# A change to a kernel

A Trainium2 kernel in Tile. Each change is traced through the code before it is run; then its result is given, and at the end why.

## The inputs

From the reference program:

~~~python
D_MODEL = 2048
BATCH = 1
SEQ = 256
DEPTH = 1
RET_HEADS = 8
RET_QK_DIM = 128
RET_V_DIM = 256
RET_CHUNK = 128
RET_ROPE_BASE = 10000.0
SWA_Q_HEADS = 32
SWA_KV_HEADS = 8
SWA_HEAD_DIM = 64
SWA_WINDOW = 128
SWA_BLOCK = 128
D_FF = 5632
NORM_EPS = 1e-6
NEG_INF = -1e30
RET_QK_W = RET_HEADS * RET_QK_DIM
RET_V_W = RET_HEADS * RET_V_DIM
SWA_Q_W = SWA_Q_HEADS * SWA_HEAD_DIM
SWA_KV_W = SWA_KV_HEADS * SWA_HEAD_DIM
IN_SIZES = [RET_QK_W, RET_QK_W, RET_V_W, RET_V_W, SWA_Q_W, SWA_KV_W, SWA_KV_W, D_MODEL, D_MODEL]
IN_WIDTH = sum(IN_SIZES)
IN_SPLITS = [int(v) for v in np.cumsum(IN_SIZES)[:-1]]
N_MOD = 9
kernel_name = 'hybrid_retention_swa_macaron_adaln'
_drawn_inputs = setup_inputs
def setup_inputs(seed: int = 0) -> dict:
    key = jax.random.key(seed)
    ks = jax.random.split(key, 18)
    f32 = jnp.float32
    D = D_MODEL
    def nrm(k, shape, scale):
        return jax.random.normal(k, shape, f32) * scale
    return {
        'x': nrm(ks[0], (BATCH, SEQ, D), 1.0),
        'c': nrm(ks[1], (BATCH, D), 1.0),
        'w_ada': nrm(ks[2], (DEPTH, D, N_MOD * D), 0.5 * D ** -0.5),
        'b_ada': nrm(ks[3], (DEPTH, N_MOD * D), 0.01),
        'norm_ffn1': 1.0 + nrm(ks[4], (DEPTH, D), 0.02),
        'w_ffn1_gu': nrm(ks[5], (DEPTH, D, 2 * D_FF), D ** -0.5),
        'w_ffn1_down': nrm(ks[6], (DEPTH, D_FF, D), D_FF ** -0.5),
        'norm_mix': 1.0 + nrm(ks[7], (DEPTH, D), 0.02),
        'w_in': nrm(ks[8], (DEPTH, D, IN_WIDTH), D ** -0.5),
        'w_ret_branch': nrm(ks[9], (DEPTH, RET_V_W, D), RET_V_W ** -0.5),
        'w_swa_branch': nrm(ks[10], (DEPTH, SWA_Q_W, D), SWA_Q_W ** -0.5),
        'w_out': nrm(ks[11], (DEPTH, D, D), D ** -0.5),
        'sinks': nrm(ks[12], (DEPTH, SWA_Q_HEADS), 1.0),
        'norm_ffn2': 1.0 + nrm(ks[13], (DEPTH, D), 0.02),
        'w_ffn2_gu': nrm(ks[14], (DEPTH, D, 2 * D_FF), D ** -0.5),
        'w_ffn2_down': nrm(ks[15], (DEPTH, D_FF, D), D_FF ** -0.5),
        'norm_final': 1.0 + nrm(ks[16], (D,), 0.02),
    }
def setup_inputs(seed=0):
    import zlib
    import numpy as np
    out = dict(_drawn_inputs(seed))
    spreads = {}
    factors = {'b_ada': 6.85,
     'norm_ffn1': 8.0,
     'norm_mix': 8.0,
     'sinks': 64.0,
     'norm_ffn2': 21.86,
     'norm_final': 8.57}
    for name, (base, spread) in spreads.items():
        noise = np.random.default_rng([zlib.crc32(name.encode()), seed]).standard_normal(out[name].shape)
        drawn = base * np.exp(spread * noise) if base else spread * noise
        out[name] = __import__('jax').numpy.asarray(drawn.astype(out[name].dtype))
    for name, factor in factors.items():
        out[name] = (out[name] * factor).astype(out[name].dtype)
    return out
~~~

## The kernel

This version passes the check below. Parts that the changes do not touch are left out, as marked.

~~~python
from contextlib import ExitStack
import numpy as np
import concourse.bass as bass
import concourse.tile as tile
from concourse import mybir
from concourse._compat import with_exitstack
F32 = mybir.dt.float32
F32R = mybir.dt.float32r
U16 = mybir.dt.uint16
AF = mybir.ActivationFunctionType
ALU = mybir.AluOpType
AX = mybir.AxisListType
PSUM = bass.MemoryType.PSUM
P = 128
S = 256
D = 2048
DFF = 5632
NT = S // P
KD = D // P
KF = DFF // P
CH = 512
KB = 4
EPS = 1e-6
RAWS = 4
EARLY = 8
RH, RDK, RDV = 8, 128, 256
QH, KVH, HD = 32, 8, 64
O_RQ, O_RK, O_RV, O_RG = 0, 1024, 2048, 4096
O_SQ, O_SK, O_SV, O_GR, O_GS = 6144, 8192, 8704, 9216, 11264
C_ID = 0
C_COS = C_ID + P
C_SIN = C_COS + NT * 64
C_MASK = C_SIN + NT * 64
C_DEC = C_MASK + 3 * P
C_END = C_DEC + RH * 2 * P
# ... lines 36 to 44 left out
    before = np.where(i[None, :] > i[:, None], 0.0, -1e30).astype(f)
# ... lines 46 to 89 left out
):
# ... lines 91 to 93 left out
    one = ctx.enter_context(tc.tile_pool(name="one", bufs=1))
    raws = ctx.enter_context(tc.tile_pool(name="raws", bufs=RAWS))
    wsp = ctx.enter_context(tc.tile_pool(name="wsp", bufs=3))
    asp = ctx.enter_context(tc.tile_pool(name="asp", bufs=2))
    slots = ctx.enter_context(tc.tile_pool(name="slots", bufs=4))
    tmp = ctx.enter_context(tc.tile_pool(name="tmp", bufs=5))
    flat = ctx.enter_context(tc.tile_pool(name="flat", bufs=3))
    back = ctx.enter_context(tc.tile_pool(name="back", bufs=4))
    two = ctx.enter_context(tc.tile_pool(name="two", bufs=2))
    psa = ctx.enter_context(tc.tile_pool(name="psa", bufs=4, space=PSUM))
    psm = ctx.enter_context(tc.tile_pool(name="psm", bufs=2, space=PSUM))
    psd = ctx.enter_context(tc.tile_pool(name="psd", bufs=2, space=PSUM))
    HALF = -0.5
    uid = [0]
    def nm(s):
        uid[0] += 1
        return f"{s}_{uid[0]}"
    def acc_bank():
        return psa.tile([P, CH], F32, tag="acc", name=nm("pa"))
    def bank():
        return psm.tile([P, CH], F32, tag="ps", name=nm("ps"))
    def side_bank():
        return psd.tile([P, CH], F32, tag="pd", name=nm("pd"))
    def t512():
        return tmp.tile([P, CH], F32, tag="t512", name=nm("t"))
    def a512():
        return t512()
    def slot():
        return slots.tile([P, KD * S], F32, tag="slot", name=nm("slot"))
    def small(n, tag):
        return two.tile([P, n], F32, tag=tag, name=nm(tag))
    small_c = one.tile([P, C_DEC], F32, tag="small_c", name="small_c")
    ident = small_c[:, C_ID : C_ID + P]
    c_row = one.tile([P, D], F32, tag="row", name="c_row")[0:1, :]
# ... lines 128 to 130 left out
    def small_loads():
        nc.scalar.dma_start(ident, consts[:, C_ID : C_ID + P])
        nc.scalar.dma_start(rows[:, P : 2 * P], b_rows[:P])
        nc.scalar.dma_start(rows[:KD, :P], norm_ffn1[0].rearrange("(k p) -> k p", p=P))
        for i, src in enumerate((norm_mix, norm_ffn2)):
            nc.gpsimd.dma_start(
                rows[i * KD : (i + 1) * KD, 3 * P :], src[0].rearrange("(k p) -> k p", p=P)
            )
        nc.gpsimd.dma_start(rows[: 9 * KD - P, 2 * P : 3 * P], b_rows[P:])
    x_sb = one.tile([P, NT, D], F32, tag="x", name="x_sb")
    eps = one.tile([P, 1], F32, tag="eps", name="eps")
# ... lines 142 to 144 left out
    sink_b = one.tile([P, QH], F32, tag="sink", name="sink_b")
    cact = one.tile([P, D], F32, tag="cact", name="cact")
    def spread(j):
        pt = acc_bank()
        nc.tensor.matmul(pt, ones, c_row[:, j * CH : (j + 1) * CH], start=True, stop=True)
        nc.scalar.activation(cact[:, j * CH : (j + 1) * CH], pt, AF.Silu)
    gains = one.tile([P, 3, KD], F32, tag="gains", name="gains")
    bcols = one.tile([P, 9, KD], F32, tag="bcols", name="bcols")
    all_b = bcols.rearrange("p m k -> p (m k)")
    def columns_first():
        pt = bank()
        nc.tensor.transpose(pt[:, :KD], rows[:KD, :P], ident[:KD, :KD])
        nc.tensor.transpose(pt[:, P : 2 * P], rows[:, P : 2 * P], ident)
        nc.scalar.mul(gains[:, 0, :], pt[:, :KD], HALF)
        nc.scalar.copy(all_b[:, :P], pt[:, P : 2 * P])
    def columns_rest():
        pt = bank()
        n, at = 2 * KD, 9 * KD - P
        with tc.issue_after(newest[-1]):
            nc.tensor.transpose(pt[:, :n], rows[:n, 3 * P :], ident[:n, :n])
            nc.tensor.transpose(
                pt[:, P : P + at], rows[:at, 2 * P : 3 * P], ident[:at, :at]
            )
        nc.vector.tensor_copy(gains[:, 1:, :].rearrange("p g k -> p (g k)"), pt[:, :n])
        nc.vector.tensor_copy(all_b[:, P:], pt[:, P : P + at])
        for m in (4, 7):
            nc.vector.tensor_scalar_add(bcols[:, m, :], bcols[:, m, :], 1.0)
    modc = one.tile([P, 9, KD], F32, tag="modc", name="modc")
    AQ = 4
    def ada_load(m, k, w, loads=1):
        src = w_ada[(m * KD + k) * P : (m * KD + k + 1) * P, :]
        for i in range(loads):
            at = slice(i * D // loads, (i + 1) * D // loads)
            nc.sync.dma_start(w[:, at], src[:, at])
    def ada_pass(k, w, sums, q, passes=AQ):
        at = slice(q * D // passes, (q + 1) * D // passes)
        nc.vector.tensor_tensor_reduce(
            out=w[:, at],
            in0=w[:, at],
            in1=cact[:, at],
            scale=1.0,
            scalar=0.0,
            op0=ALU.mult,
            op1=ALU.add,
            accum_out=sums[:, k, q : q + 1],
        )
    def ada_sums():
        return two.tile([P, KD, AQ], F32, tag="sums", name=nm("sums"))
    def ada_end(m, ks, sums, i=None, passes=AQ):
        dest = modc[:, m, ks]
        if passes > 1:
            nc.vector.tensor_reduce(
                out=dest, in_=sums[:, ks, :passes], axis=AX.X, op=ALU.add
            )
            nc.vector.tensor_add(dest, dest, bcols[:, m, ks])
        else:
            nc.vector.tensor_add(dest, sums[:, ks, 0], bcols[:, m, ks])
        if i is not None:
            nc.vector.tensor_mul(dest, dest, gains[:, i, ks])
    def raw_row():
        raw = raws.tile([P, KB, CH], F32, tag="raw", name=nm("raw"))
        return raw.rearrange("p k n -> p (k n)")
    def two_rows(both=None):
        both = slot() if both is None else both
        turn = [both[:, :D], both[:, D:]]
        def place():
            turn.append(turn.pop(0))
            return turn[-1]
        return place
    def conditioning(outputs, place, behind):
        tiles = [(m, k) for m, _, _ in outputs for k in range(KD)]
        held = {}
# ... lines 217 to 221 left out
                    for i in range(step // AQ, min((step + pace["ahead"]) // AQ + 1, len(tiles))):
# ... lines 223 to 236 left out
    def gate_out(m, row):
        ps = bank()
        nc.tensor.transpose(ps[:KD, :P], modc[:, m, :], ident)
        flat = t512()[:KD, :P]
        nc.scalar.mul(flat, ps[:KD, :P], row)
        nc.gpsimd.dma_start(gate_d[m // 3].rearrange("(k p) -> k p", p=P), flat)
    def gate_row():
        return one.tile([P, D], F32, tag="row", name=nm("row"))
    gate_d = [tc.dram_tile([D], F32, name=f"gate_d{i}") for i in range(3)]
    def gate_load(row, m):
        return nc.gpsimd.dma_start(row, gate_d[m // 3][None, :].broadcast_to([P, D]))
    pace = {"steps": iter(()), "rate": 0.0, "due": 0.0, "behind": None}
    def set_pace(outputs, halves, place, ahead):
        assert next(pace["steps"], None) is None
        pace["steps"] = conditioning(outputs, place, pace["behind"])
        pace["rate"] = len(outputs) * KD * AQ / halves
        pace["due"] = 0.0
        pace["ahead"] = ahead
    def tick():
        pace["due"] += pace["rate"]
        while pace["due"] >= 1.0:
            pace["due"] -= 1.0
            next(pace["steps"], None)
    turns = []
    def turn_step():
        for one_turn in list(turns):
            if next(one_turn, turns) is turns:
                turns.remove(one_turn)
    def soon(one_turn):
        next(one_turn)
        turns.append(one_turn)
    side = []
    def step():
        while side:
            try:
                next(side[0])
                break
            except StopIteration:
                side.pop(0)
    def load(w, kb, c0):
        raw = raws.tile([P, KB, CH], F32, tag="raw", name=nm("raw"))
        nc.sync.dma_start(raw, w[c0 // CH, :, kb * KB : (kb + 1) * KB, :])
        return raw
    def products(banks, ah, al, wh, wl, starts, ends, halves=range(NT)):
        n = ah.shape[1]
        for j in range(n):
            first, last = starts and j == 0, ends and j == n - 1
            for t in halves:
                ts = slice(t * P, (t + 1) * P)
                ps = banks[t]
                nc.tensor.matmul(ps, ah[:, j, ts], wh[:, j, :], start=first, stop=False)
                nc.tensor.matmul(ps, al[:, j, ts], wh[:, j, :], start=False, stop=False)
                newest.append(
                    nc.tensor.matmul(
                        ps, ah[:, j, ts], wl[:, j, :], start=False, stop=last
                    ).ins
                )
                del newest[:-1]
    def split(pool, tag, src, n, hi_engine="act"):
        k = src.shape[1]
        hi = pool.tile([P, 2, n], F32R, tag=tag + "h", name=nm(tag + "h"))[:, :k, :]
        lo = pool.tile([P, 2, n], F32R, tag=tag + "l", name=nm(tag + "l"))[:, :k, :]
        cast.append(nc.scalar.copy(hi, src).ins)
        del cast[:-1]
        low.append(nc.vector.tensor_sub(lo, src, hi.bitcast(F32)).ins)
        del low[:-1]
        return hi, lo
    cast, low, newest = [], [], []
    def pair_tile():
        return asp.tile([P, 2, CH], F32, tag="a", name=nm("a"))
    class Held:
        def __init__(self):
            self.hi = one.tile([P, KD, S], F32R, tag="hh", name=nm("hh"))
            self.lo = one.tile([P, KD, S], F32R, tag="hl", name=nm("hl"))
        def pair(self, k2):
            return self.hi[:, 2 * k2 : 2 * k2 + 2, :], self.lo[:, 2 * k2 : 2 * k2 + 2, :]
    class Whole:
        def __init__(self, tiles):
            self.tiles = tiles
        def pair(self, k2, home=None):
            t = self.tiles[k2 * 2 // KD]
            j = (2 * k2) % KD
            v = t.rearrange("p (k s) -> p k s", s=S)[:, j : j + 2, :]
            if home is None:
                both = pair_tile()
                home = [both[:, i].bitcast(F32R) for i in range(2)]
            hi, lo = (one_half.rearrange("p (k s) -> p k s", k=2) for one_half in home)
            nc.scalar.copy(hi, v)
            nc.vector.tensor_sub(lo, v, hi.bitcast(F32))
            return hi, lo
    def gemm_part(act, w, col0s, banks, kb, KT, ahead=None):
        pairs = [act.pair(kb * 2 + h) for h in range(2)]
        for i, c0 in enumerate(col0s):
            raw = None if ahead else load(w, kb, c0)
            for h in range(2):
                if ahead:
                    wh, wl = ahead[h]
                else:
                    wh, wl = split(wsp, "w", raw[:, 2 * h : 2 * h + 2, :], CH)
                ah, al = pairs[h]
                products(
                    banks[i], ah, al, wh, wl, kb + h == 0, kb * KB + 2 * h + 2 == KT
                )
                tick()
            turn_step()
    def gemm(act, w, col0s, KT=KD, ahead=None):
        banks = [[acc_bank() for _ in range(NT)] for _ in col0s]
        for kb in range(KT // KB):
            gemm_part(act, w, col0s, banks, kb, KT, None if kb else ahead)
            step()
        return banks
    def home_tile():
        return slots.tile([P, 2, KD * P], F32R, tag="slot", name=nm("home"))
    def views_of(home):
        return [home[:, i].rearrange("p (k n) -> p k n", n=CH) for i in range(2)]
    def home_views():
        return views_of(home_tile())
    def at_first_use(make):
        made = []
        def get():
            if not made:
                made.append(make())
            return made[0]
        return get
    def weight(w, kb, c0, home=None):
        raw = load(w, kb, c0)
        def part(h):
            src = raw[:, 2 * h : 2 * h + 2, :]
            if home is None:
                return split(wsp, "w", src, CH)
            hi, lo = (home[i][:, 2 * h : 2 * h + 2, :] for i in range(2))
            nc.scalar.copy(hi, src)
            nc.vector.tensor_sub(lo, src, hi.bitcast(F32))
            return hi, lo
        return part
    def weight_by_parts(w, kb, c0, home=None):
        raw = load(w, kb, c0)
        made = {}
        def high(h):
            if home is None:
                made[h] = [
                    wsp.tile([P, 2, CH], F32R, tag=tag, name=nm(tag)) for tag in ("wh", "wl")
                ]
            else:
                views = home()
                made[h] = [view[:, 2 * h : 2 * h + 2, :] for view in views]
            nc.scalar.copy(made[h][0], raw[:, 2 * h : 2 * h + 2, :])
        def low(h):
            hi, lo = made[h]
            pace["behind"] = nc.vector.tensor_sub(
                lo, raw[:, 2 * h : 2 * h + 2, :], hi.bitcast(F32)
            )
        return high, low, made
    def transpose_to(dest, src_of, n, ps=None):
        ps = ps or bank()
        for j in range(n):
            nc.tensor.transpose(ps[:, j * P : (j + 1) * P], src_of(j), ident)
        nc.any.tensor_copy(dest, ps[:, : n * P])
    def words(t):
        return t.bitcast(U16).rearrange("p (n i) -> p n i", i=2)
    def turn_by_dma(dest, src, pool=flat, tag="flat"):
        held = {}
        def apart():
            planes = pool.tile([P, CH], F32, tag=tag, name=nm("flat"))
            planes = planes.bitcast(U16).rearrange("p (i n) -> p i n", i=2)
            with tc.issue_after(cast[-1]):
                for i in range(2):
                    nc.scalar.copy(planes[:, i, :], words(src)[:, :, i])
            held["planes"] = planes
        def turn():
            turned = back.tile([P, 2, KB, P], U16, tag="back", name=nm("back"))
            nc.sync.dma_start_transpose(
                turned.rearrange("p i k n -> p (i k) n"),
                held["planes"].rearrange("p i n -> p (i n)"),
            )
            held["turned"] = turned
        into = dest.bitcast(U16).rearrange("p k (s i) -> p k s i", i=2)
        def together():
            with tc.issue_after(cast[-1]):
                for i in range(2):
                    nc.scalar.copy(into[:, :, :, i], held["turned"][:, i])
        return apart, turn, together
    def rsqrt(v, n):
        r = small(n, f"rs{n}")
        q = small(n, f"rq{n}")
        nc.scalar.activation(r, v, AF.Sqrt)
        nc.vector.reciprocal(r, r)
        nc.vector.tensor_mul(q, r, r)
        nc.vector.tensor_mul(q, q, v)
        nc.vector.tensor_scalar(
            out=q, in0=q, scalar1=-0.5, scalar2=1.5, op0=ALU.mult, op1=ALU.add
        )
        nc.vector.tensor_mul(r, r, q)
        return r
    def flat_tile():
        return flat.tile([P, CH], F32, tag="flat", name=nm("flat"))
    def square_sum(dest, src, unread=side_bank):
        nc.scalar.activation(unread(), src, AF.Square, accum_out=dest)
    def root_table():
        nc.scalar.activation(small(1, "root"), eps, AF.Abs_reciprocal_sqrt)
    def mean_of_three(ssq, t):
        b = small(1, "base")
        nc.vector.tensor_reduce(
            out=b, in_=ssq[:, t * 4 : t * 4 + 3], axis=AX.X, op=ALU.add
        )
        nc.vector.tensor_scalar(
            out=b, in0=b, scalar1=1.0 / D, scalar2=EPS, op0=ALU.mult, op1=ALU.add
        )
        return b
    class Root:
        def __init__(self, ssq, t):
            self.base = mean_of_three(ssq, t)
            self.last = ssq[:, t * 4 + 3 : t * 4 + 4]
            self.r, self.v, self.q = (small(1, tag) for tag in ("rs1", "var", "rq1"))
        def root(self):
            nc.scalar.activation(
                self.r, self.last, AF.Abs_reciprocal_sqrt, bias=self.base, scale=1.0 / D
            )
        def mean(self):
            nc.vector.tensor_scalar(
                out=self.v, in0=self.last, scalar1=1.0 / D, scalar2=self.base,
                op0=ALU.mult, op1=ALU.add,
            )
        def near(self):
            nc.vector.scalar_tensor_tensor(
                out=self.q, in0=self.v, scalar=self.r, in1=self.r, op0=ALU.mult, op1=ALU.mult
            )
        def nearer(self):
            nc.vector.scalar_tensor_tensor(
                out=self.r, in0=self.q, scalar=-3.0, in1=self.r, op0=ALU.add, op1=ALU.mult
            )
        def all(self):
            for piece in (self.root, self.mean, self.near, self.nearer):
                piece()
            return self.r
    def modulated(h, k, src, m_shift):
        nc.scalar.activation(
            h, src, AF.Identity,
            bias=modc[:, m_shift, k : k + 1], scale=modc[:, m_shift + 1, k : k + 1],
        )
    def parts_of_h(held, k, h):
        h = h.rearrange("p (k s) -> p k s", s=S)
        nc.scalar.copy(held.hi[:, k : k + 2, :], h)
        nc.vector.tensor_sub(held.lo[:, k : k + 2, :], h, held.hi[:, k : k + 2, :].bitcast(F32))
    def add_gated(bank, t, c0, gate, ssq):
        y = t512()
        xs = x_sb[:, t, c0 : c0 + CH]
        nc.vector.tensor_mul(y, bank, gate[:, c0 : c0 + CH])
        nc.vector.tensor_add(xs, xs, y)
        ci = c0 // CH
        square_sum(ssq[:, t * 4 + ci : t * 4 + ci + 1], xs)
    def later(work, then=None, quick=False):
        (a0, t0, m0), (a1, t1, m1) = work
        order = [a0, a1, None, None, None, t0, t1, None, m0]
        for f in order[:7] + order[7 + quick :]:
            yield
            if f is not None:
                f()
        m1()
        if then is not None:
            then()
    def later_by_pairs(work):
        for apart, _, _ in work:
            apart()
        for _ in range(5):
            yield
        for a in range(0, len(work), 2):
            for which in (1, 2):
                yield
                for parts in work[a : a + 2]:
                    parts[which]()
    def later_by_three(work):
        (a0, t0, m0), (a1, t1, m1), (a2, t2, m2), (a3, t3, m3) = work
        yield
        for fs in (
            (a0,), (a1,), (a2,), (), (t0, t1), (t2,), (a3,), (m0,), (m1,), (m2,), (), (t3,),
            (), (m3,),
        ):
            for f in fs:
                f()
            yield
    def later_at_once(work):
        for which, steps in enumerate((4, 1, 0)):
            for parts in work:
                parts[which]()
            for _ in range(steps):
                yield
    def swiglu_up(banks_g, banks_u, tiles, ci, parts=None, by_dma=False):
        k0 = ci * KB
        dest = tiles[k0 // KD].rearrange("p (k s) -> p k s", s=S)
        kk = k0 % KD
        work = []
        for t in range(NT):
            s = t512()
            g, u = banks_g[t], banks_u[t]
            if parts is not None:
                nc.vector.tensor_add(s, g, parts[0][t])
                nc.vector.tensor_add(parts[1][t], u, parts[1][t])
# ... lines 535 to 537 left out
            if by_dma:
                work.append(turn_by_dma(dest[:, kk : kk + KB, t * P : (t + 1) * P], s))
                continue
            transpose_to(
                dest[:, kk : kk + KB, t * P : (t + 1) * P],
                lambda j: s[:, j * P : (j + 1) * P],
                KB,
            )
        if work:
            turns.append(later(work))
    def ffn_up(held, w, tiles, first, bg=None, turned=(), ahead=None):
        for ci in range(first, DFF // CH):
            bg = bg or gemm(held, w, [ci * CH])[0]
            bu = gemm(held, w, [DFF + ci * CH], ahead=ahead)[0]
            swiglu_up(bg, bu, tiles, ci, by_dma=ci in turned)
            bg = ahead = None
    ORDERED = {mybir.EngineType.PE, mybir.EngineType.DVE, mybir.EngineType.Activation}
    def spare_of(held):
        return [
            t[:, KD // 2 :, :].rearrange("p (k a) s -> p k (a s)", a=2)
            for t in (held.hi, held.lo)
        ]
    def down_product(act, w, gate, KT, spare, before, after):
        ssq = small(NT * 4, "ssq")
        banks = gemm(act, w, [0, CH], KT=KT)
        for i in range(2):
            for t in range(NT):
                add_gated(banks[i][t], t, i * CH, gate, ssq)
        c0s = [2 * CH, 3 * CH]
        banks = [[acc_bank() for _ in range(NT)] for _ in c0s]
        nb = KT // KB
        for kb in range(nb - 4):
            gemm_part(act, w, c0s, banks, kb, KT)
        with tc.manual_schedule(engines=ORDERED):
            a, b = nb - 2, nb - 1
            home = home_tile().rearrange("p i (h n) -> p (i h) n", h=2)
            pairs, late = {}, {}
            def place(kb, h):
                if kb >= a:
                    halves = home[:, (kb - a) * 2 + h].rearrange("p (i n) -> p i n", i=2)
                    return [halves[:, i] for i in range(2)]
                if kb == a - 1:
                    return None
                return [back.tile([P, CH], F32R, tag="back", name=nm("back")) for _ in range(2)]
            for kb in (a - 2, a - 1, a, b):
                wt = weight(w, kb, c0s[0])
                pairs[kb] = []
                for h in range(2):
                    pairs[kb].append(act.pair(kb * 2 + h, place(kb, h)))
                    products(
                        banks[0], *pairs[kb][h], *wt(h), kb + h == 0, kb == b and h == 1
                    )
                n = {a - 2: a - 2, a - 1: a, a: b, b: a - 1}[kb]
                wt = weight(
                    w, n, c0s[1], spare if n == a - 2 else None if n < a else home_views()
                )
                late[n] = [(n, h, wt(h)) for h in range(2)]
            steps = [step for kb in (a - 2, a, a - 1, b) for step in late[kb]]
            def last(t, which):
                for kb, h, (wh, wl) in which:
                    products(
                        banks[1], *pairs[kb][h], wh, wl, kb + h == 0, kb == b and h == 1, [t]
                    )
            last(0, steps)
            before()
            root_table()
            for t in range(NT):
                add_gated(banks[0][t], t, c0s[0], gate, ssq)
            c0, y = c0s[1], {}
            def gated(t):
                y[t] = t512()
                nc.vector.tensor_mul(y[t], banks[1][t], gate[:, c0 : c0 + CH])
            def added(t):
                xs = x_sb[:, t, c0 : c0 + CH]
                nc.vector.tensor_add(xs, xs, y[t])
            def squared(t):
                square_sum(
                    ssq[:, t * 4 + 3 : t * 4 + 4], x_sb[:, t, c0 : c0 + CH], flat_tile
                )
            after(
                [Root(ssq, t) for t in range(NT)],
                (gated, added, squared),
                [lambda i=i: last(1, steps[i : i + 1]) for i in range(8)],
            )
    ORDER = """
# ... lines 623 to 630 left out
    ON_ACT = (2, 3, 3, 3, 2, 3, 3, 3)
    def into_norm(m_shift, w, c0, c1):
        held = Held()
        banks = []
        ahead = {}
        parts = {}
        def before():
            wt = weight(w, 0, c0, home_views())
            for h in range(2):
                parts[0, h] = wt(h)
        def after(roots, adding, tail):
            gated, added, squared = adding
            wide = {"w1": weight_by_parts(w, 1, c0)}
            wide["w2"] = weight_by_parts(w, 2, c0, at_first_use(home_views))
            wide["w3"] = weight_by_parts(w, 3, c0, at_first_use(home_views))
            wide["x"] = weight_by_parts(w, 0, c1)
            xn, hs, ps = {}, {}, {}
            def norm(t, kb):
                xn[t, kb] = flat_tile()
                xs = x_sb[:, t, kb * CH : (kb + 1) * CH]
                nc.vector.tensor_scalar(
                    out=xn[t, kb], in0=xs, scalar1=roots[t].r, scalar2=HALF,
                    op0=ALU.mult, op1=ALU.mult,
                )
            def turn(t, kb):
                ps[t, kb] = bank(), side_bank()
                for j in range(KB):
                    js = slice(j * P, (j + 1) * P)
                    to = ps[t, kb][j >= ON_ACT[t * 4 + kb]]
                    nc.tensor.transpose(to[:, js], xn[t, kb][:, js], ident)
            def mods(t, kb, on_act):
                if (t, kb) not in hs:
                    hs[t, kb] = t512()
                for j in range(KB):
                    if (j < ON_ACT[t * 4 + kb]) != on_act:
                        continue
# ... lines 667 to 680 left out
            def of_held(t, kb):
                ks, ts = slice(kb * KB, (kb + 1) * KB), slice(t * P, (t + 1) * P)
                h4 = hs[t, kb].rearrange("p (k s) -> p k s", s=P)
                return h4, held.hi[:, ks, ts], held.lo[:, ks, ts]
            def high(t, kb):
                h4, hi, _ = of_held(t, kb)
                nc.scalar.copy(hi, h4)
            def low(t, kb):
                h4, hi, lo = of_held(t, kb)
                nc.vector.tensor_sub(lo, h4, hi.bitcast(F32))
            def head(t, kb, h):
                if not banks:
                    banks.extend(acc_bank() for _ in range(NT))
                k2 = kb * 2 + h
                products(
                    banks, *held.pair(k2), *parts[kb, h], k2 == 0, 2 * k2 + 2 == KD, [t]
                )
# ... lines 698 to 717 left out
    held = Held()
    part = [slot() for _ in range(3)]
    tiles = [slot(), part[0]]
    ring = [tiles[0][:, :D], tiles[0][:, D:]]
    beside = [pair_tile() for _ in range(2)]
    behind = [[back.tile([P, CH], F32, tag="back", name=nm("back")) for _ in range(NT)] for _ in range(2)]
    def part_of(n):
        if n < 2:
            return behind[n]
        if n >= 14:
            return [beside[n - 14][:, t, :] for t in range(NT)]
        at = ((n - 2) % 4) * NT * CH
        return [part[(n - 2) // 4][:, at + t * CH : at + (t + 1) * CH] for t in range(NT)]
    early = [ada_sums() for _ in range(2)]
    rows_of = {}
    def place(m, k):
        if k < 1:
            rows_of[m, k] = raw_row()
        else:
            ring.append(ring.pop(0))
            rows_of[m, k] = ring[-1]
        ada_load(m, k, rows_of[m, k], 2 if k < 2 else 1)
    firsts = (2 * EARLY - 1, 2 * EARLY - 2)
    def first_tile(i, k):
        n = firsts[i]
        c0 = (n % 2) * DFF + (n // 2) * CH
        at = 2 * i + k
        nc.sync.dma_start(first_raw[:, at, :], gu[c0 // CH, :, k, :])
# ... lines 746 to 750 left out
    first_raw = raws.tile([P, KB, CH], F32, tag="raw", name=nm("raw"))
# ... lines 752 to 757 left out
    ssq = small(NT * 4, "ssq")
    r = small(NT, "rs2")
    def square(t, ci, on_act):
        dest = ssq[:, t * 4 + ci : t * 4 + ci + 1]
        xs = x_sb[:, t, ci * CH : (ci + 1) * CH]
        if on_act:
            square_sum(dest, xs, flat_tile)
            return
        nc.vector.tensor_tensor_reduce(
            out=flat_tile(), in0=xs, in1=xs, scale=1.0, scalar=0.0,
            op0=ALU.mult, op1=ALU.add, accum_out=dest,
        )
    def turned_x(k0):
        xn = [t512()[:, : 2 * P] for _ in range(NT)]
        for t in range(NT):
            nc.scalar.mul(xn[t], x_sb[:, t, k0 * P : (k0 + 2) * P], r[:, t : t + 1])
        turned = [bank()[:, :S] for _ in range(2)]
        for i in range(2):
            for t in range(NT):
                nc.tensor.transpose(
                    turned[i][:, t * P : (t + 1) * P], xn[t][:, i * P : (i + 1) * P], ident
                )
        return turned
# ... lines 781 to 795 left out
    banks, moved = {}, set()
    for n, one_bank in zip(firsts, (acc_bank, side_bank)):
        banks[n] = [one_bank() for _ in range(NT)]
    def end_of(m, k):
        dest = modc[:, m, k : k + 1]
        nc.vector.scalar_tensor_tensor(
            out=dest, in0=early[m][:, k, 0:1], scalar=early[m][:, k, 1:2],
            in1=bcols[:, m, k : k + 1], op0=ALU.add, op1=ALU.add,
        )
        if m:
            nc.vector.tensor_mul(dest, dest, gains[:, 0, k : k + 1])
    def whole_products(k, h):
        for i, n in enumerate(firsts):
            for t in range(NT):
                nc.tensor.matmul(
                    banks[n][t], h[:, k * S + t * P : k * S + (t + 1) * P],
                    first_raw[:, 2 * i + k, :], start=k == 0, stop=k == 1,
                )
# ... lines 814 to 818 left out
        for ci in (1, 2, 3):
# ... lines 820 to 824 left out
        for ci in (2, 3):
# ... lines 826 to 861 left out
    def load_blocks(n, ks):
        raw = raws.tile([P, KB, CH], F32, tag="raw", name=nm("raw"))
        c0 = (n % 2) * DFF + (n // 2) * CH
        nc.sync.dma_start(raw[:, : len(ks), :], gu[c0 // CH, :, ks[0] : ks[-1] + 1, :])
        return raw
    def visit(n, ks, ends, ticks=False):
        starts = n not in banks
        if starts:
# ... lines 870 to 876 left out
        for raw, part in pieces:
# ... lines 878 to 891 left out
    def to_parts(n):
        for p, b in zip(part_of(n), banks.pop(n)):
            if n in moved:
                nc.vector.tensor_add(p, p, b)
            else:
                with tc.issue_after(cast[-1]):
                    nc.scalar.copy(p, b)
        moved.add(n)
    ROWS_FFN1 = [(2, None, 0.5), (4, 1, None), (3, None, None)]
    row_ring = []
    def place_row():
        return row_ring[0]() if row_ring else raw_row()
    for g, ks in enumerate(groups):
        final = g == len(groups) - 1
# ... lines 906 to 944 left out
    gate = gate_row()
# ... lines 946 to 949 left out
    ffn_up(held, gu, tiles, EARLY, turned=range(EARLY, DFF // CH))
# ... lines 951 to 957 left out
    soft = one.tile([P, NT * D], F32, tag="x", name="soft")
    planes_of = one.tile([P, D], F32, tag="row", name="planes_of")
    RATE_SOFT, RATE_AFTER = 0.25, 0.95
    row_ring.clear()
    set_pace([(7, 2, None), (6, None, None), (5, None, 1.0)], 192 / 0.95, place_row, 2)
    def rows_beside():
        for _ in range(7):
            yield
        row_ring.append(two_rows(one.tile([P, 2 * D], F32, tag="x", name="rows_x")))
        pace["ahead"] = AQ
    def in_chunk(c0):
        return gemm(held, wi, [c0])[0]
    with tc.issue_after(gate_in.ins):
# ... lines 971 to 995 left out
    QUADS, HQ = QH // 4, 4
# ... lines 997 to 1055 left out
    def quad_apart():
        with tc.issue_after(cast[-1]):
            for a in range(2):
                src = logits[:, 2 * a : 2 * a + 2, :].rearrange("p h n -> p (h n)")
                for i in range(2):
                    nc.scalar.copy(planes[:, a, i, :], words(src)[:, :, i])
    def quad_turn():
        turned = [pair_tile() for _ in range(2)]
        turned = [
            t.rearrange("p i n -> p (i n)").bitcast(U16)[:, : 4 * W3] for t in turned
        ]
        for a in range(2):
            nc.sync.dma_start_transpose(
                turned[a].rearrange("p (k n) -> p k n", n=P),
                planes[:, a].rearrange("p i n -> p (i n)"),
            )
        return turned
    def quad_together(turned):
        for a in range(2):
            into = turned_p[:, 2 * a : 2 * a + 2].rearrange("p h b q -> p (h b q)")
            with tc.issue_after(low[-1]):
                for i in range(2):
                    nc.vector.tensor_copy(
                        words(into)[:, :, i], turned[a][:, i * 2 * W3 : (i + 1) * 2 * W3]
                    )
# ... lines 1081 to 1095 left out
    def softmax_heads():
        turned = {}
        for at in range(4 * (QUADS + 1) + 2):
# ... lines 1099 to 1107 left out
            if part == 3 and g >= 1:
                quad_together(turned.pop(g - 1))
                if g == QUADS:
                    dec.append(one.tile([P, D], F32, tag="row", name="dec"))
# ... lines 1112 to 1115 left out
    for ci in range(4):
# ... lines 1117 to 1122 left out
        def asking(ci=ci):
            asked.add(ci)
            if ci == 0:
                pace["rate"] = RATE_SOFT
                side.append(softmax_heads())
        soon(later(work, asking))
    qk = slot().rearrange("p (a h s) -> p a h s", a=2, h=RH)
    kept = set()
    for a, off in ((0, O_RQ), (1, O_RK)):
        for ci in range(2):
# ... lines 1133 to 1203 left out
    for ci in range(4):
# ... lines 1205 to 1208 left out
    def gates(p):
        sg = slot().rearrange("p (g i t n) -> p g i t n", g=2, i=2, t=NT)
        for g, off in ((0, O_GR), (1, O_GS)):
            for i in range(2):
                b = in_chunk(off + (2 * p + i) * CH)
                for t in range(NT):
                    nc.scalar.activation(sg[:, g, i, t, :], b[t], AF.Sigmoid)
        return sg
    first = gates(0)
    while side:
        step()
    rot = slot().rearrange("p (k s) -> p k s", s=S)
    for ci in range(4):
        b = in_chunk(O_RG + ci * CH)
        work = []
        for t in range(NT):
            u = t512()
            nc.scalar.activation(u, b[t], AF.Silu)
            nc.vector.tensor_mul(u, u, vo[:, t, ci * CH : (ci + 1) * CH])
            work.append(turn_by_dma(rot[:, ci * 4 : ci * 4 + 4, t * P : (t + 1) * P], u))
        soon(later(work, quick=ci == 3))
    gate = gate_row()
    mt = slot().rearrange("p (k s) -> p k s", s=S)
    a_ret = Whole([rot.rearrange("p k s -> p (k s)")])
    a_swa = Whole([qo.rearrange("p k s -> p (k s)")])
    for p in range(2):
        sg = first if p == 0 else gates(p)
        c0s = [(2 * p + i) * CH for i in range(2)]
        for g, a, w in ((1, a_swa, w_swa_branch), (0, a_ret, w_ret_branch)):
            assert g == 1 or not turns
            banks = gemm(a, w[0], c0s)
            for i in range(2):
                for t in range(NT):
                    nc.vector.tensor_mul(sg[:, g, i, t, :], sg[:, g, i, t, :], banks[i][t])
        work = []
        for i in range(2):
            for t in range(NT):
                m = sg[:, 0, i, t, :]
                nc.vector.tensor_add(m, m, sg[:, 1, i, t, :])
                k0 = (2 * p + i) * KB
                dest = mt[:, k0 : k0 + KB, t * P : (t + 1) * P]
                if p == 0 or i == 1:
                    work.append(turn_by_dma(dest, m, tmp, "t512"))
                    continue
                transpose_to(dest, lambda j: m[:, j * P : (j + 1) * P], KB)
        soon(later_by_pairs(work) if p == 0 else later_at_once(work))
    gate_load(gate, 5)
    x_sb = one.tile([P, NT, D], F32, tag="x", name="x_sb")
    for t in range(NT):
        nc.gpsimd.dma_start(x_sb[:, t, :], x_d[t])
    a_m = Whole([mt.rearrange("p k s -> p (k s)")])
    held, head, ahead, *calls = into_norm(6, w_ffn2_gu[0], 0, DFF)
    down_product(a_m, w_out[0], gate, KD, spare_of(held), *calls)
    gate = gate_row()
    tiles = [slot() for _ in range(3)]
    set_pace([(8, None, 0.5)], 150, two_rows(), AQ)
    pace["due"] = -5.0
    ffn_up(held, w_ffn2_gu[0], tiles, 0, head, range(DFF // CH), ahead)
    gf = one.tile([P, KD * S], F32, tag="hh", name="gf")[:, :D]
    spare = one.tile([P, 2, KD * P], F32R, tag="hl", name="spare")
    nc.gpsimd.dma_start(gf, norm_final[None, :].broadcast_to([P, D]))
    gate_load(gate, 8)
    def final(roots, adding, tail):
        for t in range(NT):
            o = [t512() for _ in range(4)]
            def scaled(ci):
                cs = slice(ci * CH, (ci + 1) * CH)
                if ci != 1:
                    nc.vector.tensor_mul(o[ci], x_sb[:, t, cs], gf[:, cs])
                else:
                    nc.vector.scalar_tensor_tensor(
                        out=o[ci], in0=x_sb[:, t, cs], scalar=HALF, in1=gf[:, cs],
                        op0=ALU.mult, op1=ALU.mult,
                    )
            for ci in range(3):
                scaled(ci)
            for piece in adding:
                piece(t)
            if t == 0:
                for f in tail:
                    f()
            scaled(3)
            r = roots[t].all()
            for ci in range(4):
                if ci != 1:
                    nc.vector.tensor_scalar(
                        out=o[ci], in0=o[ci], scalar1=r, scalar2=HALF,
                        op0=ALU.mult, op1=ALU.mult,
                    )
                else:
                    nc.scalar.mul(o[ci], o[ci], r)
                queue = nc.scalar if ci % 2 else nc.sync
                queue.dma_start(out[0, t * P : (t + 1) * P, ci * CH : (ci + 1) * CH], o[ci])
    down_product(
        Whole(tiles), w_ffn2_down[0], gate, KF, views_of(spare), lambda: None, final
    )
_INS = [
    "x",
    "c",
    "w_ada",
    "b_ada",
    "norm_ffn1",
    "w_ffn1_gu",
    "w_ffn1_down",
# ... lines 1313 to 1319 left out
    "w_ffn2_gu",
    "w_ffn2_down",
    "norm_final",
]
_BY_CHUNK = [
# ... lines 1325 to 1330 left out
    "w_ffn2_gu",
    "w_ffn2_down",
]
_OUTS = [((1, S, D), "float32")]
def kernel(**inputs):
# ... lines 1336 to 1339 left out
    from concourse.bass_utils import run_bass_kernel_spmd as _run
    nc = _bacc.Bacc("TRN2", target_bir_lowering=False, num_devices=1, dynamic_dma_scratch_size=2048)
    arrays, args = {}, []
    given = {n: inputs[n] for n in _INS}
# ... lines 1344 to 1350 left out
    for name, v in given.items():
        a = _np.ascontiguousarray(v)
        arrays[f"in_{name}_dram"] = a
        args.append(
            nc.dram_tensor(
# ... lines 1356 to 1358 left out
    for i, (shape, dtype) in enumerate(_OUTS):
        dt = _mybir.dt.from_np(_np.dtype(dtype))
        args.append(nc.dram_tensor(f"out_{i}_dram", shape, dt, kind="ExternalOutput").ap())
# ... lines 1362 to 1367 left out
~~~

## The check

Each version is built for the chip and then run in the instruction-level simulator with its race detector on. The run must end, and the outputs must be finite and agree with the reference within bounds. A version can fail by a data race, a semaphore race, a deadlock, NaN or inf, wrong values, a read of memory that it has not written, or a refusal by the build. The simulator fills memory that was never written with NaN and refuses most reads of bytes that still belong to an earlier tile. Tile gives a tile its slot at its first write; tiles of one tag take their slots in the order in which the code first writes them, while other ready work may be reordered; a deadlock over slots is found when the kernel is built.

## Change 1, to the kernel above

~~~diff
--- before.py
+++ after.py
@@ -324,7 +324,19 @@
             nc.scalar.copy(hi, v)
             nc.vector.tensor_sub(lo, v, hi.bitcast(F32))
             return hi, lo
-    def gemm_part(act, w, col0s, banks, kb, KT, ahead=None):
+    class Kept(Whole):
+        def __init__(self, tiles, home):
+            super().__init__(tiles)
+            self.home = home.rearrange("p i (h n) -> p (i h) n", h=2)
+            self.made = {}
+        def pair(self, k2, home=None):
+            if k2 < 4:
+                return super().pair(k2, home)
+            if k2 not in self.made:
+                both = self.home[:, k2 - 4, :].rearrange("p (i n) -> p i n", i=2)
+                self.made[k2] = super().pair(k2, [both[:, i] for i in range(2)])
+            return self.made[k2]
+    def gemm_part(act, w, col0s, banks, kb, KT, ahead=None, close=None):
         pairs = [act.pair(kb * 2 + h) for h in range(2)]
         for i, c0 in enumerate(col0s):
             raw = None if ahead else load(w, kb, c0)
@@ -334,9 +346,8 @@
                 else:
                     wh, wl = split(wsp, "w", raw[:, 2 * h : 2 * h + 2, :], CH)
                 ah, al = pairs[h]
-                products(
-                    banks[i], ah, al, wh, wl, kb + h == 0, kb * KB + 2 * h + 2 == KT
-                )
+                ends = kb * KB + 2 * h + 2 == KT or (i == close and h == 1)
+                products(banks[i], ah, al, wh, wl, kb + h == 0, ends)
                 tick()
             turn_step()
     def gemm(act, w, col0s, KT=KD, ahead=None):
@@ -483,6 +494,8 @@
         xs = x_sb[:, t, c0 : c0 + CH]
         nc.vector.tensor_mul(y, bank, gate[:, c0 : c0 + CH])
         nc.vector.tensor_add(xs, xs, y)
+        if ssq is None:
+            return
         ci = c0 // CH
         square_sum(ssq[:, t * 4 + ci : t * 4 + ci + 1], xs)
     def later(work, then=None, quick=False):
@@ -557,7 +570,7 @@
             t[:, KD // 2 :, :].rearrange("p (k a) s -> p k (a s)", a=2)
             for t in (held.hi, held.lo)
         ]
-    def down_product(act, w, gate, KT, spare, before, after):
+    def down_product(act, w, gate, KT, spare, before, after, parted=False):
         ssq = small(NT * 4, "ssq")
         banks = gemm(act, w, [0, CH], KT=KT)
         for i in range(2):
@@ -567,12 +580,20 @@
         banks = [[acc_bank() for _ in range(NT)] for _ in c0s]
         nb = KT // KB
         for kb in range(nb - 4):
-            gemm_part(act, w, c0s, banks, kb, KT)
+            gemm_part(act, w, c0s, banks, kb, KT, close=1 if parted and kb == nb - 5 else None)
+        if parted:
+            for t in range(NT):
+                add_gated(banks[1][t], t, c0s[1], gate, None)
+            banks[1] = [acc_bank() for _ in range(NT)]
         with tc.manual_schedule(engines=ORDERED):
             a, b = nb - 2, nb - 1
-            home = home_tile().rearrange("p i (h n) -> p (i h) n", h=2)
+            kept = isinstance(act, Kept)
+            if not kept:
+                home = home_tile().rearrange("p i (h n) -> p (i h) n", h=2)
             pairs, late = {}, {}
             def place(kb, h):
+                if kept and kb >= a:
+                    return None
                 if kb >= a:
                     halves = home[:, (kb - a) * 2 + h].rearrange("p (i n) -> p i n", i=2)
                     return [halves[:, i] for i in range(2)]
@@ -593,10 +614,13 @@
                 )
                 late[n] = [(n, h, wt(h)) for h in range(2)]
             steps = [step for kb in (a - 2, a, a - 1, b) for step in late[kb]]
-            def last(t, which):
+            def last(t, which, to=None, cs=slice(0, CH)):
+                to = banks[1] if to is None else to
                 for kb, h, (wh, wl) in which:
+                    starts = kb == a - 2 and h == 0 if parted else kb + h == 0
                     products(
-                        banks[1], *pairs[kb][h], wh, wl, kb + h == 0, kb == b and h == 1, [t]
+                        to, *pairs[kb][h], wh[:, :, cs], wl[:, :, cs],
+                        starts, kb == b and h == 1, [t],
                     )
             last(0, steps)
             before()
@@ -604,6 +628,31 @@
             for t in range(NT):
                 add_gated(banks[0][t], t, c0s[0], gate, ssq)
             c0, y = c0s[1], {}
+            if parted:
+                cols = [slice(i * CH // 2, (i + 1) * CH // 2) for i in range(2)]
+                ends = [banks[1][1], bank()]
+                def half_done(i):
+                    cs = cols[i]
+                    yh = t512()[:, cs]
+                    xs = x_sb[:, 1, c0 + cs.start : c0 + cs.stop]
+                    nc.vector.tensor_mul(
+                        yh, ends[i][:, cs], gate[:, c0 + cs.start : c0 + cs.stop]
+                    )
+                    nc.vector.tensor_add(xs, xs, yh)
+                    dest = small(1, "base2") if i == 0 else ssq[:, 7:8]
+                    nc.scalar.activation(
+                        flat_tile()[:, cs], xs, AF.Square, accum_out=dest
+                    )
+                    return dest
+                after(
+                    [Root(ssq, t) for t in range(NT)],
+                    (lambda t: add_gated(banks[1][t], t, c0, gate, ssq), half_done),
+                    [
+                        lambda i=i: last(1, steps, [None, ends[i][:, cols[i]]], cols[i])
+                        for i in range(2)
+                    ],
+                )
+                return
             def gated(t):
                 y[t] = t512()
                 nc.vector.tensor_mul(y[t], banks[1][t], gate[:, c0 : c0 + CH])
@@ -1256,7 +1305,7 @@
     x_sb = one.tile([P, NT, D], F32, tag="x", name="x_sb")
     for t in range(NT):
         nc.gpsimd.dma_start(x_sb[:, t, :], x_d[t])
-    a_m = Whole([mt.rearrange("p k s -> p (k s)")])
+    a_m = Kept([mt.rearrange("p k s -> p (k s)")], home_tile())
     held, head, ahead, *calls = into_norm(6, w_ffn2_gu[0], 0, DFF)
     down_product(a_m, w_out[0], gate, KD, spare_of(held), *calls)
     gate = gate_row()
@@ -1269,25 +1318,35 @@
     nc.gpsimd.dma_start(gf, norm_final[None, :].broadcast_to([P, D]))
     gate_load(gate, 8)
     def final(roots, adding, tail):
+        whole, half_done = adding
         for t in range(NT):
             o = [t512() for _ in range(4)]
-            def scaled(ci):
-                cs = slice(ci * CH, (ci + 1) * CH)
+            def scaled(ci, part=slice(0, CH)):
+                cs = slice(ci * CH + part.start, ci * CH + part.stop)
+                to = o[ci][:, part]
                 if ci != 1:
-                    nc.vector.tensor_mul(o[ci], x_sb[:, t, cs], gf[:, cs])
+                    nc.vector.tensor_mul(to, x_sb[:, t, cs], gf[:, cs])
                 else:
                     nc.vector.scalar_tensor_tensor(
-                        out=o[ci], in0=x_sb[:, t, cs], scalar=HALF, in1=gf[:, cs],
+                        out=to, in0=x_sb[:, t, cs], scalar=HALF, in1=gf[:, cs],
                         op0=ALU.mult, op1=ALU.mult,
                     )
             for ci in range(3):
                 scaled(ci)
-            for piece in adding:
-                piece(t)
             if t == 0:
+                whole(t)
                 for f in tail:
                     f()
-            scaled(3)
+                scaled(3)
+            else:
+                first = half_done(0)
+                scaled(3, slice(0, CH // 2))
+                base = roots[t].base
+                nc.vector.scalar_tensor_tensor(
+                    out=base, in0=first, scalar=1.0 / D, in1=base, op0=ALU.mult, op1=ALU.add
+                )
+                half_done(1)
+                scaled(3, slice(CH // 2, CH))
             r = roots[t].all()
             for ci in range(4):
                 if ci != 1:
@@ -1300,7 +1359,7 @@
                 queue = nc.scalar if ci % 2 else nc.sync
                 queue.dma_start(out[0, t * P : (t + 1) * P, ci * CH : (ci + 1) * CH], o[ci])
     down_product(
-        Whole(tiles), w_ffn2_down[0], gate, KF, views_of(spare), lambda: None, final
+        Whole(tiles), w_ffn2_down[0], gate, KF, views_of(spare), lambda: None, final, True
     )
 _INS = [
     "x",
~~~

### Trace

1. Hunks in order.
 - `Kept(Whole)`: keeps pairs 4..7 in a `slot`-tag tile.
 - `gemm_part`: gets `close`, which sets stop on bank pair `close` at h=1.
 - `add_gated`: returns before squaring when `ssq is None`.
 - `down_product`: gets `parted`, an early drain of `banks[1]`, two new `acc` tiles, and no home of its own for `Kept`.
 - `last`: gets `to` and column slice `cs`.
 - The parted tail: two 256-column halves for t=1 in `banks[1][1]` and a new `ps` bank, `half_done`, and the tag `base2`.
 - `a_m`: becomes `Kept`.
 - `final`: reordered, with half-width `scaled` and an updated `base`.
 - The last call passes True.

2. Shapes of `Kept`. `home_tile()` is [128, 2, 2048] F32R. "p i (h n) -> p (i h) n" with h=2 gives [128, 4, 1024]. Index `k2 - 4` runs 0..3 for k2 = 4..7, and KD/2 = 8 pairs end at 7. Each row splits to two [128, 512] halves, which `Whole.pair` views as [128, 2, 256]. These are the same pieces as the old `home[:, (kb - a) * 2 + h]` with a=2.

3. Are the kept pairs made after `mt` is complete? In the first `gemm` over `a_m`, pairs 4, 5 come at kb=2 and pairs 6, 7 at kb=3. For p=1 the chunk i=0 (k 8..11) is written by `transpose_to` directly. Chunk i=1 (k 12..15) goes through `later_at_once`. `soon` runs `apart`, the fourth `turn_step` issues the turns, and the fifth runs `together`. kb=0 and kb=1 give four steps and kb=2 gives two more. So `together` is traced inside kb=2, and pairs 6, 7 are read at kb=3. The program-order dependency therefore covers them.

4. Does the earlier home write starve the four `slot` buffers? Around `w_out`, the printed users are `qo`, `rot`, `mt` and `sg` of p=1. `qo` and `rot` are last read by the branch gemms, and `sg` by the `apart` copies, all ahead of kb=2. Home takes a freed one. Inside the manual section the two `home_views()` for n=a and n=b take two more: mt, home, late a, late b make four. `before()` needs a fifth, taken from `mt`. Its last read is pair 3 at kb=1 in the section, since kb=2,3 now return `made`. That is earlier than it was, so no cycle arises here.

5. Does `place` touch an undefined `home` for `Kept`? For kb >= a it returns None first. kb=1 returns None (a `pair_tile`, two in all, asp has 2), and kb=0 uses `back`. In the unparted path `last` keeps `kb + h == 0`, `cs` is the full 512, and the eight tail lambdas are unchanged. The body of `after` is partly left out, but it receives the same interface.

6. Parted product, nb = 44/4 = 11, a=9, b=10. The free loop runs kb 0..6. At kb=6, `close=1` and h=1 give `ends`, so `banks[1]` gets stop on its last matmul for both t. `banks[0]` stays open into kb=7..10, where start is false and stop is at kb=10, h=1. For `banks[1]`, contributions 0..6 are drained into x. The rest is `steps` = 7, 9, 8, 10, two halves each. start falls on kb=7, h=0, the first one issued, and stop on kb=10, h=1, the last. All 44 k-blocks are counted once.

7. PSUM slots. `psa` has four: two for `banks[0]`, two for the old `banks[1]`. The new pair waits for `add_gated(..., None)`, whose DVE reads stand before the manual section. `last(0, steps)` writes the new t=0 bank and the tail writes the t=1 bank. Both old ones are released without needing anything from the section.

8. The halves: `to=[None, ends[i][:, cols[i]]]`, indexed with t=1. The output is [128, 256] and the moving operand `wh[:, j, cs]` is 256 wide. Could the second group's start clear the first group's bits? The Trainium skill's PSUM page says a first matmul clears the whole 2 KiB bank. Here half 0 lies in an `acc` bank and half 1 in a `ps` bank, so each start clears only its own. `half_done(i)` reads only `ends[i][:, cols[i]]`, exactly the written columns. Reading half 0 while PE writes half 1 meets different banks, so there is no collision.

9. Are the weights and pairs still alive for the second sweep over `steps`? n=7 lies in `spare`, n=9 and n=10 in freed slots of tag `slot` (`tiles[0]` is last read at kb 3, `tiles[1]` at kb 7). n=8 lies in the last two `wsp` pairs. No later `wsp`, `slot`, `back` or `pair_tile` write exists, so nothing claims them.

10. `tmp` has 5 buffers. For t=0: o0, o1, o2, then y in `whole`, then o3 = five. For t=1: three o tiles take y's slot and slots released by the output DMAs, which stand earlier in the code. Then `yh` is the fourth and `o[3]` (first half) the fifth. The second `yh` takes the first's slot after its `tensor_add`, ahead in DVE order. ACT's queued DMAs wait only on t=0 arithmetic, so no cycle forms.

11. Statistics. For t=0, `add_gated` writes `ssq[:, 3:4]` before `roots[0].all()`. For t=1, `Root` computed `base` from ssq columns 4..6 over D plus EPS, all written by then. `half_done(0)` returns `base2`, and `base = first/D + base`. `half_done(1)` writes `ssq[:, 7:8]`, which is `roots[1].last`. `root` and `mean` follow both, giving the full sum over 2048 columns. The update is [128, 1] SBUF operands on VectorE, all starting at partition 0, and legal.

12. `scaled(3, ...)` runs after each half's add: columns 1536..1791, then 1792..2047, of x and gf, into the first and then the second half of `o[3]`. Together they fill `o[3]` before the final scaling and DMA. The sign is right: `nearer` leaves the factor -2, and HALF is applied once per chunk. ci=1 still has it in `scaled`.

13. Space: the one new tag is `base2`, [128, 1] F32 in a two-buffer pool, some 64 padded bytes. Visible big tiles: slots 64K, raws 32K, wsp 24K, asp 8K, tmp 10K, flat 6K, back 8K, hh+hl 32K, x 16K, row and cact 16K, small_c 3K; about 219K. Several small tiles are left out, so the total cannot be formed, and a tight fit remains an open doubt. PSUM stays at 4+2+2 banks.

14. Weighing: no fault was found. The riskiest new access is the t=1 group split over two banks and read half by half. It is closed by `ends = [banks[1][1], bank()]` with matching `cols[i]` in write and read. The forecast is a pass, with a small residual for space and the unseen lines.

Verdict before the run: it passes the check (chance of passing: 84 in 100).

### Result

The version passed the check. It also gave the right result on a Trainium2 chip.

## Why change 1 passed

A near version deadlocked:

~~~text
DeadlockException: Deadlock detected!
Tile gf_16191 (needed by I-16193, InstDMACopy from kernel.py::1322) is waiting for a slot of tag 'hh' of pool 'one' (bufs=1); all of that tag's slots are held by hh_2105_12115.
Tile home_2196_12658 (needed by I-12661, InstTensorCopy from kernel.py::380) is waiting for a slot of tag 'slot' of pool 'slots' (bufs=4); all of that tag's slots are held by home_2103_12113, home_2104_12114, home_2177_12518, home_2184_12559.
Tile raw_2214_12695 (needed by I-12696, InstDMACopy from kernel.py::278) is waiting for a slot of tag 'raw' of pool 'raws' (bufs=4); all of that tag's slots are held by raw_2197_12659, raw_2211_12689, raw_2212_12691, raw_2213_12693.
[cut]
~~~

From that version to this one (the hunks that bear on the fault; 8 others are left out):

~~~diff
--- before.py
+++ after.py
@@ -326,16 +326,16 @@
             return hi, lo
     class Kept(Whole):
-        def __init__(self, tiles, homes):
+        def __init__(self, tiles, home):
             super().__init__(tiles)
-            self.homes = [
-                one_home.rearrange("p i (h n) -> p (i h) n", h=2) for one_home in homes
-            ]
+            self.home = home.rearrange("p i (h n) -> p (i h) n", h=2)
             self.made = {}
         def pair(self, k2, home=None):
+            if k2 < 4:
+                return super().pair(k2, home)
             if k2 not in self.made:
-                both = self.homes[k2 // 4][:, k2 % 4, :].rearrange("p (i n) -> p i n", i=2)
+                both = self.home[:, k2 - 4, :].rearrange("p (i n) -> p i n", i=2)
                 self.made[k2] = super().pair(k2, [both[:, i] for i in range(2)])
             return self.made[k2]
-    def gemm_part(act, w, col0s, banks, kb, KT, ahead=None):
+    def gemm_part(act, w, col0s, banks, kb, KT, ahead=None, close=None):
         pairs = [act.pair(kb * 2 + h) for h in range(2)]
         for i, c0 in enumerate(col0s):
@@ -596,5 +593,5 @@
             pairs, late = {}, {}
             def place(kb, h):
-                if kept:
+                if kept and kb >= a:
                     return None
                 if kb >= a:
@@ -1310,5 +1306,5 @@
     for t in range(NT):
         nc.gpsimd.dma_start(x_sb[:, t, :], x_d[t])
-    a_m = Kept([mt.rearrange("p k s -> p (k s)")], [home_tile() for _ in range(2)])
+    a_m = Kept([mt.rearrange("p k s -> p (k s)")], home_tile())
     held, head, ahead, *calls = into_norm(6, w_ffn2_gu[0], 0, DFF)
     down_product(a_m, w_out[0], gate, KD, spare_of(held), *calls)
~~~

The tightest place is tag `slot` (4 buffers) in the `w_out` product. Inside the ordered section `mt`, the kept home and the two `home_views()` tiles for kb 2 and 3 fill all four. `before()` then asks for a fifth through `weight(w, 0, c0, home_views())`. It gets the buffer of `mt`, whose last read is the pair made at kb=1. The kept home stays in use until the tail's `last(1, ...)`, traced after `before()`.

The near version kept all eight pairs in `[home_tile() for _ in range(2)]`. Both homes were needed by the tail, so freeing `mt` was not enough. The message lists `home_2103` and `home_2104`, which are consecutive names and very likely those two, then `home_2177` and `home_2184`, likely the late weights. The waiting `home_2196` directly precedes `raw_2197`, matching the home and load of `before()`. The waits on `hh` and `raw` likely follow from that stall.

Here `if k2 < 4: return super().pair(k2, home)` and `if kept and kb >= a: return None` send pairs 0 to 3 to `back` and `pair_tile`, leaving one kept home. The rule comes from the code's buffer count and the message: a slot is free only after its tile's last use.

The trace in hindsight. Step 4 decided it: it counted mt, home, late a, late b as four and gave the fifth request the buffer of `mt`, last read at kb=1. Step 4 covers the same tag and the same request on which the near version stopped.

Step 13's recount gives 219 KiB for the listed tiles; its doubt about a tight fit is settled by the build. Step 8's split over `banks[1][1]` and `bank()` is borne out by the pass and by the right result on the chip.

Steps 2 to 4 rest on printed lines, but the body of `after`, which takes further homes by `at_first_use(home_views)`, is partly left out; the pass settles its slot demand.

To carry over. When a change keeps operands in slots of a shared tag to reuse them later, count the slots held up to the last reader of the kept tiles, and check that every request traced before that reader can still get one.
